# A change to a kernel

A Trainium2 kernel in raw Bass. Each change is traced through the code before it is run; then its result is given, and at the end why.

## The inputs

From the reference program:

~~~python
D_MODEL = 1024
BATCH = 1
SEQ = 512
DEPTH = 1
DEC_BATCH = 8
DEC_SEQ = 4
PAST_LEN = 2048
PAGE_SIZE = 128
HEAD_DIM = 64
N_MLSTM_HEADS = 8
N_NSA_HEADS = 8
N_KV_HEADS = 2
GQ = N_NSA_HEADS // N_KV_HEADS
MLSTM_W = N_MLSTM_HEADS * HEAD_DIM
NSA_W = N_NSA_HEADS * HEAD_DIM
MIX_WIDTH = MLSTM_W + NSA_W
KV_W = N_KV_HEADS * HEAD_DIM
MLSTM_CHUNK = 64
MLSTM_CONV = 4
CMP_BLOCK = 32
SEL_BLOCK = 64
SEL_TOPK = 16
WINDOW = 512
NSA_QBLOCK = 64
N_BUCKETS = 32
MAX_DISTANCE = 128
D_FF = 2688
FFN_CONV = 3
ALPHA = (2.0 * DEPTH) ** 0.25
BETA = (8.0 * DEPTH) ** -0.25
LN_EPS = 1e-5
IN_SIZES = (2 * MLSTM_W, MLSTM_W, MLSTM_W, N_MLSTM_HEADS, N_MLSTM_HEADS,
            NSA_W, KV_W, KV_W, KV_W, KV_W, KV_W, KV_W, 3 * N_NSA_HEADS)
IN_WIDTH = sum(IN_SIZES)
kernel_name = "hymba_mlstm_nsa_convffn_decode_step"
~~~

The reference program's inputs, by name, type and shape:

~~~text
x_prompt: float32 [1, 512, 1024]
x_sample: float32 [8, 4, 1024]
cache_nsa_kv: float32 [160, 128, 4, 2, 64]
cache_win_kv: float32 [8, 512, 2, 2, 64]
state_mlstm_c: float32 [8, 8, 64, 64]
state_mlstm_n: float32 [8, 8, 64]
state_mlstm_m: float32 [8, 8]
state_mlstm_conv: float32 [8, 3, 1024]
state_ffn_conv: float32 [8, 2, 5376]
page_table: int32 [8, 16]
w_in: float32 [1024, 3368]
b_in: float32 [3368]
mlstm_conv_w: float32 [4, 1024]
mlstm_conv_b: float32 [1024]
mlstm_norm_w: float32 [512]
nsa_pool_w: float32 [2, 32, 2]
rel_bias: float32 [32, 8]
w_out: float32 [1024, 1024]
ln1_w: float32 [1024]
ln1_b: float32 [1024]
w_up: float32 [1024, 5376]
b_up: float32 [5376]
ffn_conv_w: float32 [3, 5376]
ffn_conv_b: float32 [5376]
w_down: float32 [2688, 1024]
b_down: float32 [1024]
ln2_w: float32 [1024]
ln2_b: float32 [1024]
~~~

## The kernel

This version passes the check below. Parts that the changes do not touch are left out, as marked.

~~~python
import math
from contextlib import ExitStack
import numpy as np
import concourse.bass as bass
from concourse import mybir
F32 = mybir.dt.float32
F32R = mybir.dt.float32r
I32 = mybir.dt.int32
ALU = mybir.AluOpType
ACT = mybir.ActivationFunctionType
AX = mybir.AxisListType.X
D = 1024
KD = D // 128
T = 512
QT = T // 128
NB, TS = 8, 4
# ... lines 17 to 21 left out
H, HD = 8, 64
# ... lines 23 to 36 left out
PAIRS, LAG = QT * 2 * GQ, 2
# ... lines 38 to 49 left out
Z_MQ, Z_MK, Z_MO, Z_MV = 11, 15, 19, 23
# ... lines 51 to 61 left out
C32, NC32 = table(("trib", 32), ("selend", 32), ("selb", 8), ("bm", 8), ("maskb", 32),
# ... lines 63 to 68 left out
def constants():
# ... lines 70 to 91 left out
    d = {"trib": same & (r[:, None] <= r[None, :]),
         "selend": same & (r[:, None] % 4 == 3),
         "selb": r[:, None] == 4 * np.arange(8)[None, :],
         "bm": r[:, None] // 4 == np.arange(8)[None, :],
# ... lines 96 to 163 left out
def layer(nc, a):
    with ExitStack() as ctx:
# ... lines 166 to 180 left out
        xt, zt, wring, whi_f, mixt, arena = (sb(*t) for t in large("", F32))
# ... lines 182 to 213 left out
        def k32(name):
            n, w = C32[name]
            return c32[:, n:n + w]
# ... lines 217 to 223 left out
        tv = arena[:, 0:2080].rearrange("p (i h c) -> p i h c", i=QT, h=H)
        tk = arena[:, 2080:4640].rearrange("p (i c) -> p i c", i=QT + 1)
        tkv = arena[:, 4640:7200].rearrange("p (i k c) -> p i k c", i=QT + 1, k=4)
# ... lines 227 to 250 left out
        tvs = gfx[0:32, 0:512]
# ... lines 252 to 259 left out
        wvs = zt[0:32, Z_MQ, 0:512]
        wks = zt[0:32, Z_MQ + 1, 0:512]
# ... lines 262 to 326 left out
        x_hi, x_lo, m_hi, m_lo = sem("x_hi"), sem("x_lo"), sem("m_hi"), sem("m_lo")
# ... lines 328 to 343 left out
        sd_in, sd_pe, sd_dve, sd_x, sd_e, sd_at = (sem(n) for n in ("sd_in", "sd_pe", "sd_dve", "sd_x", "sd_e", "sd_at"))
        sd_int, sd_iv, sd_hn, sd_vx, sd_u, sd_cn = (sem(n) for n in ("sd_int", "sd_iv", "sd_hn", "sd_vx", "sd_u", "sd_cn"))
        sd_end, sd_qz, sd_qm, sd_sc, sd_cm = (sem(n) for n in ("sd_end", "sd_qz", "sd_qm", "sd_sc", "sd_cm"))
# ... lines 347 to 395 left out
        def bc(ap, n):
            return ap.unsqueeze(len(ap.shape)).broadcast_to(list(ap.shape) + [n])
# ... lines 398 to 437 left out
        def mixed_low(dve, n):
            hi, f, lo = mix_piece(n)
            dve.wait_ge(m_hi, n + 1)
            low(dve, lo, f, hi).then_inc(m_lo, 1)
# ... lines 442 to 517 left out
        def _(sp):
# ... lines 519 to 566 left out
            sp.wait_ge(ml_s, QT)
            sp.dma_start(n0, a["n0"]).then_inc(sd_in, 16)
            sp.wait_ge(ml_ce, QT)
            sp.dma_start(a["out_c_p"], carried[:, QT % 2]).then_inc(st_cp, 16)
# ... lines 571 to 574 left out
            sp.wait_ge(sd_dve, 4)
            sp.dma_start(a["out_m_s"], s32[:, 24:32]).then_inc(stored, 16)
            load_weights(I_OUT + RING)
            sp.wait_ge(sd_end, 2)
            sp.dma_start(a["out_n_s"], n0).then_inc(st_n, 16)
            load_weights(I_OUT + RING + 1)
            sp.wait_ge(sd_cn, 4)
            sp.dma_start(a["out_c_s"], ctv).then_inc(st_cs, 16)
            load_weights(I_OUT + RING + 2)
            sp.wait_ge(st_cs, 16)
            sp.dma_start(hf, a["hf"]).then_inc(consts, 16)
            for i in range(I_OUT + RING + 3, len(ITEMS)):
                load_weights(i)
                if i == I_UP + RING:
                    sp.wait_ge(stored, 64)
                b = i - I_UP - RING
                if 0 <= b < NB:
                    sp.dma_start(a["out_win_s"][b], a["win"][b, TS:, :]).then_inc(stored, 16)
            sp.wait_ge(f_last, UP)
            sp.dma_start(a["out_fconv"], fc).then_inc(stored, 16)
            for m in range(KD):
                sp.wait_ge(ln_y, m + 1)
                sp.dma_start(a["out_y"][:, m, :], xt[:, m, :]).then_inc(stored, 16)
            sp.wait_ge(stored, 16 * (5 + NB + KD))
            for s in (st_cp, st_n, st_cs):
                sp.wait_ge(s, 16)
        @block.gpsimd
        def _(pool):
            pool.memset(uq[:, :, 0:3], 0.0).then_inc(prep, 1)
            pool.memset(ga[:, 0:T], 1.0).then_inc(prep, 1)
            pool.memset(gl[:, :], 0.0).then_inc(gl_set, 1)
            pool.wait_ge(gl_set, 1)
            pool.memset(gl[32:40, :], 1.0)
            pool.memset(gl[96:104, :], 1.0).then_inc(gl_set, 1)
            pool.wait_ge(gl_set, 2)
            pool.memset(qb, 0.0).then_inc(nd_z, 1)
            issued = [0]
            pool.wait_ge(xin[KD // 2 - 1], 16)
            for i in range(-SG, 0):
                stream_keys(pool, mybir.EngineType.Pool, 1, 0, i)
                issued[0] += 1
            pool.wait_ge(consts, NCONST)
            for n in range(ZT):
                for _, (g, i, h) in HALVES[n]:
                    stream(pool, mybir.EngineType.Pool, 1, issued, g, i, h)
            pool.wait_ge(nd_s, SETS * GROUPS)
            pool.memset(rows, 0.0).then_inc(gl_set, 1)
            pool.wait_ge(gl_set, 3)
            for s in range(2):
                for q in range(2):
                    pool.tensor_copy(by_block(rows[64 * q:64 * q + 8, s]),
                                     bc(by_head(ident[0:8, 0:8])[:, q], 128)).then_inc(ml_rc, 1)
            pool.wait_ge(g_rdy, 1)
            pool.tensor_copy(gl[64:72, 0:T], gi[:, 0:T]).then_inc(ml_rc, 1)
            pool.wait_ge(ml_rc, 5)
            def masked_rows(c):
                if c >= 2:
                    pool.wait_ge(ml_d, c - 1)
                    pool.wait_ge(ml_wv, c + 1)
                for q in range(2):
                    last = pool.tensor_tensor(by_block(rows[64 * q + 32:64 * q + 40, c % 2]),
                                              gm_neg[:, 128 * c:128 * c + 128].unsqueeze(1).broadcast_to([8, 4, 128]),
                                              bc(by_head(ident[32:40, 32:40])[:, q], 128), ALU.mult)
                last.then_inc(ml_r, 1)
                pool.wait_ge(ml_r, c + 1)
            for c in range(2):
                masked_rows(c)
            pool.wait_ge(w_used, ZT)
            pool.memset(tv[:, :, :, HD:HD + 1], 1.0).then_inc(prep, 1)
            pool.memset(scp, 0.0).then_inc(prep, 1)
            pool.wait_ge(g_em, 1)
            pool.wait_ge(prep, 3)
            pool.wait_ge(tok_k_ev, 2 * (QT + 1))
            pool.wait_ge(stored, 16 * 3)
            for i in range(QT):
                pool.wait_ge(tok_v_ev, i + 1)
                pool.tensor_tensor(wv[:, i, :, :], tv[:, i, :, :], bc(emp[:, 64 + 8 * i:72 + 8 * i], HD + 1),
                                   ALU.mult).then_inc(ml_wv, 1)
                if i >= 2:
# ... lines 654 to 659 stand in the diff
            for t in range(4):
                c3 = ctv[:, t, :].rearrange("p (b e) -> p b e", b=NB)
                pool.tensor_tensor(c3, c3, bc(scb[:, 8 * t:8 * t + 8], HD), ALU.mult).then_inc(sd_cm, 1)
            pool.wait_ge(sd_end, 2)
            pool.wait_ge(consts, NCONST + 16)
            pool.memset(uf[:, :, 0:2], 0.0).then_inc(prep, 1)
            for n in range(UP):
                pool.wait_ge(f_u, n + 1)
                pool.tensor_copy(fc[:, n, 0:2], uf[:, n % 4, 512:514])
                pool.tensor_copy(fc[:, n, 2:18].rearrange("p (b t) -> p b t", b=NB),
                                 by_sequence(uf, n, 6)[:, :, 4:6]).then_inc(f_last, 1)
        @block.scalar
        def _(act):
            def link(ins):
                step(act, "act", ins)
            act.dma_start(col[:, :], a["cols"]).then_inc(consts, 16)
            def x_high(k):
                act.wait_ge(xin[k // 2], 16)
                high(act, arena_hi[:, k, :], xt[:, k, :]).then_inc(x_hi, 1)
            for k in range(2):
                x_high(k)
            split_hi(act, 0)
            for k in range(2, KD):
                x_high(k)
            split_hi(act, 1)
            def silu(n):
                act.wait_ge(conv_done, n + 1)
                t = tq[:, n % 2, :]
                act.activation(zt[:, Z_MQ + n, 0:T], t[:, 0:T], ACT.Silu)
                act.activation(zt[:, Z_MQ + n, T:NT].rearrange("p (b t) -> p b t", b=NB),
                               by_sequence(tq, n, 7)[:, :, 0:TS], ACT.Silu).then_inc(silu_done, 1)
            def conv_rows(m):
                n = Z_MQ + m
                if m == 0:
                    act.wait_ge(prep, 1)
                if m >= 2:
                    act.wait_ge(conv_done, m - 1)
                u = uq[:, m % 2, :]
                us = u[:, 515:571].rearrange("p (b t) -> p b t", b=NB)
                act.activation(us[:, :, 0:3], hm[:, m, :].rearrange("p (b t) -> p b t", b=NB), ACT.Copy)
                act.activation(u[:, 3:515].rearrange("p (c t) -> p c t", c=2), q4[n % 2][:, :, 0:HALF],
                               ACT.Identity, bias=vec("b_in", n))
                act.activation(us[:, :, 3:7], q4[n % 2][:, 1, HALF:HALF + NS].rearrange("p (b t) -> p b t", b=NB),
                               ACT.Identity, bias=vec("b_in", n)).then_inc(z_act, 1)
            def sigmoid_rows(n):
                if n == Z_G:
                    dst, src, b = gsig[:, :], q4[n % 2][G_N:G_N + 24], vec("b_in", n, G_N, G_N + 24)
                else:
                    dst, src, b = zt[:, n, :], q4[n % 2], vec("b_in", n)
                act.activation(dst[:, 0:T].rearrange("p (c t) -> p c t", c=2), src[:, :, 0:HALF],
                               ACT.Sigmoid, bias=b)
                act.activation(dst[:, T:NT], src[:, 1, HALF:HALF + NS], ACT.Sigmoid, bias=b).then_inc(z_act, 1)
            def bundle(*name):
                act.wait_ge(nd_t, BUNDLE[name] + 1)
                return bank[5 + TURN[name] % 2]
            def keys_t(g, i):
                t, n = bundle("keys", g, i), SETS * g + (i + SG) // SG
                if n >= 1:
                    act.wait_ge(nd_s, n)
                act.activation(skt[i % SG], t, ACT.Copy).then_inc(nd_te, 1)
            def new_scores(g):
                t = bundle("new_scores", g)
                if g >= 1:
                    act.wait_ge(rel_out, 16)
                    act.wait_ge(nw_p, g)
                act.activation(score[:, g, PAST:SCW], t[:, 0:32], ACT.Copy)
                act.activation(sw[:, 512:544], t[:, 32:64], ACT.Copy).then_inc(nd_te, 1)
            def new_values():
                t = bundle("new_values")
                act.activation(vnt.rearrange("p k c -> p (k c)"), t[0:32, 0:256], ACT.Copy).then_inc(nd_te, 1)
            def compressed(p):
                act.wait_ge(pg_used, SG * PAGES * (p + 1))
                c = bank[4].rearrange("p (s e c) -> p s e c", s=SG, e=2)
                act.activation(craw, c[:, :, 0, :].unsqueeze(2).broadcast_to([128, SG, 2, HD]), ACT.Copy)
# ... lines 734 to 797 left out
            for n in range(ZT):
# ... lines 799 to 820 left out
                if TAIL - H <= n < TAIL:
                    act.wait_ge(rel_out, 16)
                    h = n - TAIL + H
                    act.dma_start(relrow.ap()[h], relone.ap()[h].unsqueeze(0).broadcast_to([128, NREL])).then_inc(rel_out, 16)
# ... lines 825 to 832 left out
            def token_columns(i):
                n = 128 if i < QT else NS
                act.wait_ge(tok_t, 3 * i + 2)
                act.activation(tk[0:n, i, :], bank[3][0:n, :], ACT.Copy, scale=QS).then_inc(tok_k_ev, 1)
# ... lines 837 to 861 left out
            for m in range(PAIRS + LAG):
# ... lines 863 to 869 left out
                if 2 < m < 4 * QT + 2 and m % 4 == 3:
# ... lines 871 to 880 left out
                if m == 20:
                    act.wait_ge(ml_s, QT)
# ... lines 883 to 889 left out
            act.wait_ge(ml_n, QT)
            act.activation(var[:, :], var[:, :], ACT.Sqrt, bias=epsc[:, :], scale=1.0 / HD).then_inc(ml_sd, 1)
            act.wait_ge(np_mx, QT)
# ... lines 893 to 900 left out
            act.wait_ge(sd_pe, 5)
# ... lines 902 to 905 left out
            act.wait_ge(sd_end, 1)
# ... lines 907 to 994 left out
            for c in range(QT):
# ... lines 996 to 1005 left out
        def _(dve):
# ... lines 1007 to 1056 left out
            def gate_maxima():
# ... lines 1058 to 1060 left out
                dve.tensor_tensor(ga[:, 512:544].rearrange("p (c h) -> p c h", h=H), bc(gm[:, 127:T:128], H),
                                  ident[0:8, 0:8].unsqueeze(1).broadcast_to([8, QT, H]), ALU.mult)
# ... lines 1063 to 1074 left out
            def table_rows():
# ... lines 1076 to 1082 left out
                for g in range(GROUPS):
                    dve.tensor_tensor(biasn[:, g, :].rearrange("p (b t) -> p b t", b=NB),
                                      bank[4][:, 0:TS].unsqueeze(1).broadcast_to([128, NB, TS]),
                                      k128("maskn")[:, 32 * g:32 * g + 32].rearrange("p (b t) -> p b t", b=NB), ALU.add)
                dve.tensor_copy(biasc, bank[4][:, 4:68])
            def sample_queries():
# ... lines 1089 to 1096 left out
                link(dve.tensor_tensor(gtmp.rearrange("p (n h) -> p n h", h=H),
                                       bank[7][:, 0:48].rearrange("p (n h) -> p n h", h=H),
                                       k128("headmask").unsqueeze(1).broadcast_to([128, 6, H]), ALU.mult))
# ... lines 1100 to 1148 left out
            def select(p):
# ... lines 1150 to 1157 left out
                for u in range(QUADS):
                    s3 = score[:, p, 512 * u:512 * u + 512].rearrange("p (n c) -> p n c", n=8)
                    dve.tensor_tensor_reduce(out=s3, in0=s3, in1=bc(left[:, 8 * u:8 * u + 8], PAST // NBLK), scale=1.0,
# ... lines 1161 to 1234 left out
            def token_columns(i):
                dve.wait_ge(tok_t, 3 * i + 1)
                if i < QT:
                    dve.tensor_copy(tv[:, i, :, 0:HD], bank[2].rearrange("p (h c) -> p h c", h=H)).then_inc(tok_v_ev, 1)
                else:
                    dve.tensor_copy(tvs, bank[2][0:NS, :]).then_inc(tok_v_ev, 1)
            def cmp_scores(i):
# ... lines 1242 to 1253 left out
                dve.tensor_tensor(v, v, bc(cmx, n), ALU.subtract).then_inc(np_cx, 1)
            def cmp_probs(i):
# ... lines 1256 to 1261 left out
                dve.tensor_tensor(v, v, bc(gsc, 4 * i + 4), ALU.mult).then_inc(np_cp, 1)
# ... lines 1263 to 1287 left out
            def decay(c):
                dve.wait_ge(ml_d, c + 1)
                dve.tensor_tensor(by_block(wx), by_block(q4[1].rearrange("p b c -> p (b c)")),
                                  causal.unsqueeze(1).broadcast_to([128, H, 128]), ALU.min).then_inc(ml_x, 1)
            def by_token_row(c0, n, t):
                return q4[1][:, :, c0:c0 + n].rearrange("p q (t e) -> p q t e", t=t)
            def carry(c):
# ... lines 1295 to 1300 left out
                link(dve.tensor_tensor(comb, by_token_row(0, 260, 4), bc(by_head(emp[:, 96 + 8 * c:104 + 8 * c]), HD + 1),
                                       ALU.mult))
                link(dve.tensor_tensor(made, kept, bc(rescale[:, 4 * c:4 * c + 4].rearrange("p (b t) -> p b t", b=2), HD + 1),
# ... lines 1304 to 1310 left out
            def divided(c):
# ... lines 1312 to 1323 left out
                ins = dve.tensor_tensor(hv, num[:, :, :, 0:HD], bc(r, HD), ALU.mult)
# ... lines 1325 to 1329 left out
            def centred_heads(c):
                hv, s8 = hc[:, c, :, :], s4[:, 0:8]
                link(dve.tensor_reduce(s8, hv, AX, ALU.add))
                link(dve.scalar_tensor_tensor(out=hv, in0=bc(s8, HD), scalar=-1.0 / HD, in1=hv,
# ... lines 1334 to 1344 left out
            for g in range(GROUPS):
                dve.tensor_copy(mixt[:, 4:8, T + 16 * g:T + 16 * g + 16], mixd[:, g])
            dve.wait_ge(prep, 3)
            dve.wait_ge(tb_in, 16)
            for m in range(PAIRS + 2):
                i, c = m // 8, m % 8
                if c == 3 and i >= 1:
                    mixed(i - 1)
                if m < PAIRS:
                    logits(m)
                if 1 <= m <= PAIRS:
                    gated(m - 1)
                if m < 2:
                    for n in ((0, 1, 2), (3, 4))[m]:
                        token_columns(n)
                if m == 2:
                    dve.wait_ge(np_kv, 1)
                    dve.tensor_tensor(vblk, bank[7][:, 0:HD].unsqueeze(1).broadcast_to([128, H, HD]),
                                      bc(k128("hblk"), HD), ALU.mult).then_inc(np_kvs, 1)
                if m < PAIRS and c == 4:
                    cmp_scores(i)
                if m < PAIRS and c == 6:
                    cmp_probs(i)
                if 2 <= m < 4 * QT + 2:
                    mlstm[(m - 2) % 4]((m - 2) // 4)
                if 6 <= m < 4 * QT + 6 and m % 4 == 2:
                    centred_heads((m - 6) // 4)
                if 6 <= m < 4 * QT + 6 and m % 4 == 3:
                    head_variance((m - 7) // 4)
                if m == 21:
                    mixed_low(dve, 0)
                if m in (23, 25):
                    out_split_lo(dve, (m - 23) // 2)
                if m == 29:
                    mixed_low(dve, 1)
            dve.wait_ge(sd_qz, 1)
            dve.tensor_copy(qm[:, :, :, 0:TS], zt[:, Z_MQ:Z_MQ + 4, T:NT].rearrange("p t (b q) -> p t b q", b=NB)) \
                .then_inc(sd_qm, 1)
            mixed(QT - 1)
            dve.wait_ge(ml_sd, 1)
            link(dve.reciprocal(var[:, :], var[:, :]))
            dve.tensor_tensor(hc[:, :, :, :].rearrange("p j h d -> p (j h) d"),
                              hc[:, :, :, :].rearrange("p j h d -> p (j h) d"), bc(var[:, :], HD),
                              ALU.mult).then_inc(ml_hn, 1)
            mixed_low(dve, 2)
            for t in range(4):
                dve.wait_ge(ml_t, t + 1)
                dve.scalar_tensor_tensor(out=mixt[:, t, 0:T], in0=bank[4 + t % 2], scalar=vec("norm_w", t),
                                         in1=zt[:, Z_MO + t, 0:T], op0=ALU.mult, op1=ALU.mult).then_inc(ml_mx, 1)
            s = lambda c: s32[:, 8 * c:8 * c + 8]
            F_, G_, M_, MT, X1, X3, X4, XN, WI, WKE, SCE, EM, DN, QN, T1, VS = (s(c) for c in range(16))
            dve.wait_ge(sd_pe, 1)
            link(dve.tensor_copy(F_, bank[7][0:32, 0:8]))
            link(dve.tensor_tensor(G_, gcol[0:32, 72:80], F_, ALU.subtract))
            g3 = gd.rearrange("p (h s) -> p h s", h=H)
            w3 = gmk.rearrange("p (h s) -> p h s", h=H)
            dve.tensor_tensor(g3, bc(G_, 32), ident[0:32, 0:32].unsqueeze(1).broadcast_to([32, 8, 32]),
                              ALU.mult).then_inc(sd_dve, 1)
            dve.wait_ge(sd_pe, 2)
            link(dve.tensor_tensor(w3, bank[7][0:32, 64:320].rearrange("p (h s) -> p h s", h=H),
                                   k32("maskb").unsqueeze(1).broadcast_to([32, 8, 32]), ALU.add))
            link(dve.tensor_reduce(M_, w3, AX, ALU.max))
            dve.tensor_tensor(M_, M_, m0, ALU.max).then_inc(sd_dve, 1)
            dve.wait_ge(sd_dve, 2)
            dve.tensor_tensor(w3, w3, bc(M_, 32), ALU.subtract).then_inc(sd_x, 1)
            link(dve.tensor_tensor(MT, F_, M_, ALU.add))
            dve.tensor_tensor(X1, m0, M_, ALU.subtract)
            dve.tensor_scalar(XN, MT, -1.0, None, ALU.mult)
            dve.wait_ge(sd_pe, 4)
            dve.tensor_tensor(X3, G_, bank[7][0:32, 8:16], ALU.subtract)
            dve.tensor_tensor(X4, m0, bank[7][0:32, 8:16], ALU.subtract).then_inc(sd_x, 1)
            dve.wait_ge(sd_e, 1)
            dve.wait_ge(sd_pe, 3)
# ... lines 1418 to 1429 stand in the diff
                dve.tensor_tensor(vexp[:, h % 4, :].rearrange("p (b e) -> p b e", b=NB),
                                  wvs[:, HD * h:HD * h + HD].unsqueeze(1).broadcast_to([32, NB, HD]),
                                  bc(k32("bm"), HD), ALU.mult).then_inc(sd_vx, 1)
            dve.tensor_reduce(DN, aa.rearrange("p (h s) -> p h s", h=H), AX, ALU.add)
            q8 = tmp[:, 0, :].rearrange("p (h b) -> p h b", h=H)
            link(dve.tensor_tensor(q8, bank[5][0:32, 256:320].rearrange("p (h b) -> p h b", h=H),
                                   k32("bm").unsqueeze(1).broadcast_to([32, 8, 8]), ALU.mult))
# ... lines 1437 to 1444 stand in the diff
                wi = WI.rearrange("p (t c) -> p c t", c=2)[:, c]
                dve.tensor_tensor(out, bank[1 - c][0:32, 256 * c:256 * c + 256].rearrange("p (t d) -> p t d", t=4), bc(wi, HD),
                                  ALU.mult).then_inc(sd_iv, 1)
            dve.wait_ge(sd_iv, 2)
            dve.wait_ge(sd_pe, 6)
            link(dve.tensor_tensor(hcs, inter, bank[6][0:32, :].rearrange("p (h d) -> p h d", h=H), ALU.add))
            dve.wait_ge(sd_dve, 5)
            link(dve.tensor_scalar(T1, DN, -1.0, None, ALU.mult))
            link(dve.tensor_tensor(T1, T1, DN, ALU.max))
            link(dve.tensor_tensor(T1, T1, EM, ALU.max))
            link(dve.reciprocal(T1, T1))
            link(dve.tensor_tensor(hcs, hcs, bc(T1, HD), ALU.mult))
            link(dve.tensor_reduce(T1, hcs, AX, ALU.add))
            link(dve.scalar_tensor_tensor(out=hcs, in0=bc(T1, HD), scalar=-1.0 / HD, in1=hcs,
# ... lines 1459 to 1464 stand in the diff
                dve.tensor_copy(scb[p].rearrange("p (t b) -> p t b", t=4),
                                bank[7][p, 320:384].rearrange("p (t c b) -> p c t b", t=4, c=2)[:, c]).then_inc(sd_sc, 1)
            link(dve.tensor_copy(sc8[:, :], bank[7][0:8, 384:392]))
# ... lines 1468 to 1487 stand in the diff
                dve.wait_ge(sd_u, 2 * t + 2)
                dve.tensor_tensor(ctv[:, t, :], ctv[:, t, :], bank[6 + t % 2], ALU.add).then_inc(sd_cn, 1)
            def residual(base, m):
                t = xt[:, m, :]
                if base == 0:
                    if m == 0:
                        dve.wait_ge(xin2, 16 * KD)
                    else:
                        link(dve.scalar_tensor_tensor(out=t, in0=t, scalar=ALPHA, in1=norm_rows[0][0], op0=ALU.mult,
                                                      op1=ALU.subtract))
                else:
                    link(dve.tensor_tensor(t, raw_lo[:, m, 0:NT].bitcast(F32), raw_hi[:, m, 0:NT].bitcast(F32), ALU.add))
                    link(dve.tensor_tensor(t, t, rstd, ALU.mult))
                    link(dve.scalar_tensor_tensor(out=t, in0=mean, scalar=vec("ln1_w", m), in1=t, op0=ALU.mult,
                                                  op1=ALU.subtract))
                    link(dve.tensor_scalar(t, t, -ALPHA, var[:, m:m + 1], ALU.mult, ALU.add))
                    if m >= 1:
                        link(dve.tensor_tensor(t, t, norm_rows[1][0], ALU.subtract))
            def added(base, m):
                dve.wait_ge(w_used, I_OUT + m + 1 if base == 0 else I_DOWN + DOWN_PARTS * (m + 1))
                t = xt[:, m, :]
                t2, p = t[:, 0:T].rearrange("p (c t) -> p c t", c=2), q4[(m + 1) % 2]
                if base == 0 and m == 0:
                    dve.scalar_tensor_tensor(out=t2, in0=t2, scalar=ALPHA, in1=p[:, :, 0:HALF], op0=ALU.mult, op1=ALU.add)
                    dve.scalar_tensor_tensor(out=t[:, T:NT], in0=t[:, T:NT], scalar=ALPHA, in1=p[:, 1, HALF:HALF + NS],
                                             op0=ALU.mult, op1=ALU.add).then_inc(ln_d, 1)
                else:
                    dve.tensor_tensor(t2, t2, p[:, :, 0:HALF], ALU.add)
                    dve.tensor_tensor(t[:, T:NT], t[:, T:NT], p[:, 1, HALF:HALF + NS], ALU.add).then_inc(ln_d, 1)
            def first_shifted(base):
                dve.wait_ge(ln_act, act_stat(base // KD, "shift"))
                dve.wait_ge(ln_d, unshifted(base // KD))
                dve.tensor_tensor(xt[:, 0, :], xt[:, 0, :], norm_rows[base // KD][0], ALU.subtract).then_inc(ln_d, 1)
                dve.wait_ge(ln_d, shifted_rows(base // KD, 0))
            def sums(base, m):
                dve.wait_ge(ln_d, shifted_rows(base // KD, m))
                total = norm_rows[base // KD][1]
                link(dve.tensor_tensor(total, total, xt[:, m, :], ALU.add))
            def sums_of_squares(base, m):
                dve.wait_ge(ln_q, base + m + 1)
                squares, sq_m = norm_rows[base // KD][2:4]
                dve.tensor_tensor(squares, squares, sq_m, ALU.add).then_inc(ln_a, 1)
                dve.wait_ge(ln_a, (KD - 1) * (base // KD) + m)
            def raw_low(m):
                dve.wait_ge(rw_hi, m + 1 if m == 0 else m + 2)
                dve.scalar_tensor_tensor(out=raw_lo[:, m, 0:NT], in0=xt[:, m, :], scalar=vec("ln1_w", m),
                                         in1=raw_hi[:, m, 0:NT].bitcast(F32), op0=ALU.mult,
                                         op1=ALU.subtract).then_inc(rw_lo, 1)
            def variance(n):
                dve.wait_ge(ln_pe, pe_stat(n, "tokens"))
                link(dve.tensor_copy(var[:, 8:13], bank[6][:, 0:5]))
                link(dve.tensor_tensor(var[:, 8:13], var[:, 8:13], var[:, 8:13], ALU.mult))
                dve.tensor_tensor(tok5[:, :], bank[7][:, 0:5], var[:, 8:13], ALU.subtract).then_inc(ln_dve, 1)
            def inverse(n):
                dve.wait_ge(ln_act, act_stat(n, "root"))
                if n == 1:
                    dve.reciprocal(tok5[:, :], tok5[:, :]).then_inc(ln_dve, 1)
                    return
                link(dve.reciprocal(tok5[:, :], tok5[:, :]))
                dg = scaled[0]
                dve.tensor_tensor(by_block(dg[:, 0:T]), ident.unsqueeze(1).broadcast_to([128, 4, 128]),
                                  bc(tok5[:, 0:4], 128), ALU.mult)
                dve.tensor_tensor(dg[:, T:NT], ident[:, 128 - NS:128], tok5[:, 4:5].broadcast_to([128, NS]),
                                  ALU.mult).then_inc(ln_dve, 1)
            for m in range(KD):
                if m == 1:
                    first_shifted(0)
                    link(dve.tensor_copy(norm_rows[0][1], xt[:, 0, :]))
                    dve.wait_ge(rw_hi, 2)
                    for c, name in ((NT, "ln1_w"), (NT + 1, "ln1_b")):
                        low(dve, raw_lo[:, :, c], col[:, COL[name][0]:COL[name][0] + KD], raw_hi[:, :, c])
                    raw_low(0)
# ... lines 1560 to 1660 left out
        def _(pe):
# ... lines 1662 to 1791 left out
            def outputs_compressed(p):
                copied("importance", p)
                for s in range(SG):
                    output(s, ptc, vcs[:, s, :].unsqueeze(1).broadcast_to([128, NG, HD]))
# ... lines 1796 to 1872 left out
            for n in range(ZT):
# ... lines 1874 to 1884 left out
                def gates_turned():
                    pe.wait_ge(rel_sb, 1)
                    pe.wait_ge(g_rdy, 1)
                    for i in range(QT):
# ... lines 1889 to 1895 left out
                    for i in range(QT + 1):
                        c = 128 if i < QT else NS
                        mm = pe.transpose(b6[0:c, 96 + 24 * i:120 + 24 * i], gsig[:, 128 * i:128 * i + c], ident[0:24, 0:24])
                    mm.then_inc(g_tr, 1)
                if n == 5:
                    pe.wait_ge(g_col, 1)
                    for g in range(GROUPS):
                        mm = pe.matmul(bank[7][:, 24 * g:24 * g + 24], k32("rowsel")[:, 128 * g:128 * g + 128],
# ... lines 1904 to 1916 left out
            def unused_products(b, n):
                for _ in range(n):
                    pe.matmul(bank[b], xt_r[:, KD - 1, 104:232], xt_r[:, KD - 1, 232:488].unsqueeze(1).broadcast_to([128, 2, 256]), start=True, stop=True)
            def token_columns(i):
                n = 128 if i < QT else NS
# ... lines 1922 to 1929 left out
            def cmp_keys_and_values():
                pe.wait_ge(tok_v_ev, QT + 1)
                pe.wait_ge(tok_k_ev, 2 * QT + 2)
                pe.wait_ge(g_col, 1)
                for i in range(QT):
                    for g in range(NG):
                        p = slice(64 * g, 64 * g + 64)
                        pe.matmul(b6[p, 4 * i:4 * i + 4], tkv[:, i, 0, p], wkey[:, g, :], start=True, stop=True)
                        mm = pe.matmul(b7[p, 0:HD], wrep[:, g, 16 - 4 * i:80 - 4 * i], tkv[:, i, 1, p], start=(i == 0), stop=(i == QT - 1))
# ... lines 1939 to 1998 left out
            def exponents(c):
# ... lines 2000 to 2002 left out
                else:
                    pe.wait_ge(tok_v_ev, QT + 1)
                    pe.wait_ge(tok_k_ev, 2 * QT + 2)
# ... lines 2006 to 2009 left out
            def states(c):
                pe.wait_ge(ml_x, c + 1)
                pe.wait_ge(ml_wv, c + 1)
                for t in range(4):
                    for q in range(2):
                        h, at = 2 * t + q, 260 + 65 * (t % 2)
                        mm = pe.matmul(bank[2 + t // 2][64 * q:64 * q + 64, at:at + 65], tk[:, c, HD * h:HD * h + HD],
# ... lines 2017 to 2040 left out
            def out_products(m, ks, c):
                cols = (slice(0, HALF), slice(HALF, NT))[c]
                out = q4[(m + 1) % 2][:, c, 0:cols.stop - cols.start]
                for k in ks:
                    wh = out_whi[m][k // 4][:, 128 * (k % 4):128 * (k % 4) + 128]
                    wl = wring_r[:, (I_OUT + m) % RING, 128 * k:128 * k + 128]
                    hi, lo = mix_hi[1 - k // 4][:, k % 4, cols], mixt_lo[:, (k + 4) % KD, cols]
                    for n, (w, x) in enumerate(((wh, hi), (wh, lo), (wl, hi))):
                        mm = pe.matmul(out, w, x, start=(k == 0 and n == 0), stop=(k == KD - 1 and n == 2),
                                       skip_group_check=True)
                return mm
            mlstm = (exponents, states, scores, values)
            for m in range(PAIRS + LAG + 1):
                i, c = m // 8, m % 8
                if m == 27:
                    pe.wait_ge(m_lo, 1)
                    pe.wait_ge(w_lo, I_OUT + 1)
                if m in (27, 28):
                    out_products(0, (2 * m - 54, 2 * m - 53), 0)
# ... lines 2060 to 2062 left out
                if m > PAIRS:
                    out_products(1, (2 * (m - PAIRS) - 2, 2 * (m - PAIRS) - 1), 0)
                if m < PAIRS:
                    scores_n(m)
                if m == 0:
                    for n in range(3):
                        token_columns(n)
                if m == 1:
                    for n in range(3, QT + 1):
                        unused_products(4, (3, 9)[n - 3])
                        token_columns(n)
                    unused_products(4, 3)
                    cmp_keys_and_values()
                if 2 <= m < 4 * QT + 2:
                    mlstm[(m - 2) % 4]((m - 2) // 4)
                if m >= 8 and c == 2:
                    cmp_values(i - 1)
                if m >= LAG + 1:
                    values_n(m - LAG - 1)
                if LAG <= m < PAIRS + LAG:
                    transposed(m - LAG)
                if m < PAIRS and c == 3:
                    cmp_scores(i)
                if m < PAIRS and c == 7:
                    cmp_transposed(i)
            half = lambda h: slice(64 * (h % 2), 64 * (h % 2) + 64)
            pe.wait_ge(sd_qm, 1)
            pe.wait_ge(sd_in, 48)
            for t in range(4):
                for b in range(NB):
                    for c in range(2):
                        at = 256 * c + HD * t
                        mm = pe.matmul(bank[1 - c][0:32, at:at + HD],
                                       qm[half(c), t].rearrange("p b x -> p (b x)")[:, 32 * b:32 * b + 32],
                                       ctv[half(c), t, HD * b:HD * b + HD], start=(c == 0 and t == 0 and b == 0),
                                       stop=(b == NB - 1), skip_group_check=True)
                        if t == 3 and b == NB - 1:
                            mm.then_inc(sd_int, 1)
            pe.wait_ge(np_mx, QT)
            pe.wait_ge(ml_hn, 1)
            pe.wait_ge(np_te, NG * PAIRS)
            for t in range(4):
                if t >= 2:
                    pe.wait_ge(ml_mx, t - 1)
                for j in range(QT):
                    mm = pe.transpose(bank[4 + t % 2][:, 128 * j:128 * j + 128],
                                      hc[:, j, 2 * t:2 * t + 2, :].rearrange("p h d -> p (h d)"), ident)
                mm.then_inc(ml_t, 1)
            b7, b5, b4 = bank[7], bank[5], bank[4]
            pe.matmul(b7[0:32, 0:8], k32("trib"), gcol[0:32, 80:88], start=True, stop=True).then_inc(sd_pe, 1)
            pe.wait_ge(m_lo, 3)
            out_products(0, range(4), 1)
            pe.wait_ge(sd_dve, 1)
            pe.matmul(b7[0:32, 64:320], ones[0:32, 0:32], gd, start=True, stop=True).then_inc(sd_pe, 1)
            pe.wait_ge(ml_n, QT)
            pe.wait_ge(ml_mx, 4)
            pe.wait_ge(sd_in, 48)
            for h in (0, 2, 4, 6, 1, 3, 5, 7):
                if h == 1:
                    step(pe, "pe", mm)
                q = zt[half(h), Z_MQ + h // 2, T:NT]
                pe.matmul(b5[0:32, 32 * h:32 * h + 32], q, zt[half(h), Z_MK + h // 2, T:NT], start=True, stop=True)
                mm = pe.matmul(b5[0:32, 256 + 8 * h:264 + 8 * h], q, ntv[half(h), h // 2, :], start=True, stop=True)
            mm.then_inc(sd_pe, 1)
            pe.wait_ge(sd_dve, 2)
            pe.matmul(b7[0:32, 8:16], k32("selend"), s32[:, 16:24], start=True, stop=True).then_inc(sd_pe, 1)
            pe.wait_ge(sd_dve, 3)
            for h in range(H):
                mm = pe.transpose(b4[0:32, 32 * h:32 * h + 32], aa[:, 32 * h:32 * h + 32], ident[0:32, 0:32])
            mm.then_inc(sd_pe, 1)
            pe.wait_ge(sd_at, 1)
            for h in range(H):
                mm = pe.matmul(b6[0:32, HD * h:HD * h + HD], at_sb[:, 32 * h:32 * h + 32],
                               tvs[:, HD * h:HD * h + HD], start=True, stop=True)
            mm.then_inc(sd_pe, 1)
# ... lines 2138 to 2145 stand in the diff
                if t >= 2:
                    pe.wait_ge(sd_cn, t - 1)
                pe.matmul(bank[6 + t % 2][half(h), :], tk[0:32, QT, HD * h:HD * h + HD], vexp[:, h % 4, :],
                          start=True, stop=True).then_inc(sd_u, 1)
            def decode_rows():
                pe.wait_ge(sd_hn, 2)
                for t in range(4):
                    mm = pe.transpose(b4[:, 32 * t:32 * t + 32], hcs[:, 2 * t:2 * t + 2, :].rearrange("p h d -> p (h d)"),
                                      ident[0:32, 0:32])
                mm.then_inc(sd_pe, 1)
            def average(src, out, first=True, last=True):
                pe.matmul(out[:, 0, 0:HALF], avg, src[:, 0:HALF], start=first, stop=last)
                return pe.matmul(out[:, 1, 0:HALF + NS], avg, src[:, HALF:NT], start=first, stop=last)
            def token_means(src, out, first=True, last=True):
                for j, t in enumerate((0, 128, 256, 384, NT - 128)):
                    mm = pe.matmul(out[:, j:j + 1], src[:, t:t + 128], avg[:, 0:1], start=(first and j == 0), stop=last,
                                   skip_group_check=True)
                return mm
            def first_mean(n):
                pe.wait_ge(ln_d, unshifted(n))
                average(xt[:, 0, :], q4[2]).then_inc(ln_pe, 1)
            def means():
                pe.wait_ge(ln_a, KD - 1)
                token_means(norm_rows[0][1], bank[6])
                average(norm_rows[0][1], q4[2]).then_inc(ln_pe, 1)
                token_means(norm_rows[0][2], bank[7]).then_inc(ln_pe, 1)
            def spread(n):
                if n == 0:
                    pe.wait_ge(ln_dve, 2)
                else:
                    pe.wait_ge(ln_act, 7)
                pe.matmul(bank[6], ones, scaled[0][:, 0:T], start=True, stop=True)
                pe.matmul(bank[7][:, 0:NS], ones, scaled[0][:, T:NT], start=True, stop=True).then_inc(ln_pe, 1)
            def first_tiles():
                pe.wait_ge(m_lo, 7)
                out_products(0, range(4, KD), 0)
                pe.wait_ge(sd_iv, 2)
                out_products(1, range(4, KD), 0)
# ... lines 2184 to 2196 stand in the diff
                state_update(5)
            def out_tile(m):
                if m == 2:
                    pe.wait_ge(ln_d, unshifted(0))
                if m >= 3:
                    pe.wait_ge(ln_d, shifted_rows(0, m - 2))
                project(q4[(m + 1) % 2], I_OUT + m, 1, lambda n: mix_hi[1 - n // 4][:, n % 4, :], lambda n: mixt_lo[:, (n + 4) % KD, :],
                        KD, None, [(3, state_update, (6,)), (3, state_update, (7,))] if m == 2 else ())
            def down_tile(m):
                if m == 2:
                    pe.wait_ge(ln_d, unshifted(1))
                elif m >= 3:
                    pe.wait_ge(ln_d, shifted_rows(1, m - 2))
                else:
                    pe.wait_ge(f_u, UP - 1 + m)
                project(q4[(m + 1) % 2], I_DOWN + DOWN_PARTS * m, DOWN_PARTS, f_hi_of, by_k(zt_lo), KP,
                        f_lo if m == 0 else None, [(3, first_mean, (1,))] if m == 1 else ())
            first_tiles()
            for m in range(2, KD):
                out_tile(m)
            for n in range(UP):
                if n < 2:
                    pe.wait_ge(ln_d, shifted_rows(0, KD - 2 + n))
                else:
                    pe.wait_ge(f_u, n - 1)
                project(q4[(n + 1) % 2], I_UP + n, 1, by_k(raw_hi), by_k(raw_lo), KD, rw_lo if n == 0 else None,
                        {0: [(4, means, ())], 1: [(2, spread, (0,))]}.get(n, ()), NT + 2)
            for m in range(KD):
                down_tile(m)
            pe.wait_ge(ln_a, 2 * KD - 3)
            total, squares = norm_rows[1][1:3]
            average(total, q4[2], last=False).then_inc(ln_pe, 1)
            pe.wait_ge(ln_d, shifted_rows(1, KD - 1))
            average(xt[:, KD - 1, :], q4[2], first=False).then_inc(ln_pe, 1)
            pe.wait_ge(ln_a, 2 * KD - 2)
            token_means(total, bank[6])
            pe.wait_ge(ln_a, 2 * KD - 1)
            token_means(squares, bank[7]).then_inc(ln_pe, 1)
            spread(1)
def feature_columns():
    groups = [2 * 512, 512, 512, 8, 8, 512] + [128] * 6 + [24]
    start = np.cumsum([0] + groups)
    qk, v, o, i, f, nq = start[0:6]
    gates = [-1] * 128
    gates[G_I:G_I + 8] = range(i, i + 8)
    gates[G_F:G_F + 8] = range(f, f + 8)
    gates[G_N:G_N + 24] = range(start[12], start[12] + 24)
    tiles = [gates]
    tiles += [[nq + HD * (g * GQ + j) + d for g in range(NG) for d in range(HD)] for j in range(GQ)]
    ck, cv, sk, sv, wk, wv = start[6:12]
    tiles += [list(range(c, c + 128)) for c in (sk, wk, sv, wv, ck, cv)]
    tiles += [list(range(qk + 128 * n, qk + 128 * n + 128)) for n in range(8)]
    tiles += [list(range(o + 128 * n, o + 128 * n + 128)) for n in range(4)]
    tiles += [list(range(v + 128 * n, v + 128 * n + 128)) for n in range(4)]
    return np.array(tiles)
def take(w, tiles):
    out = np.zeros(w.shape[:-1] + tiles.shape, w.dtype)
    out[..., tiles >= 0] = w[..., tiles[tiles >= 0]]
    return out
def pieces(w, kt):
    k, n, _ = w.shape
    w = w.reshape(k // (128 * kt), kt, 128, n, 128).transpose(3, 0, 2, 1, 4)
    return np.ascontiguousarray(w.reshape(-1, 128, kt * 128))
def columns(v):
    return v.reshape(-1, 128).T
def lay_out(i):
    f = np.float32
    g = {k: np.asarray(v) for k, v in i.items()}
    o = {}
    x = np.concatenate([g["x_prompt"].reshape(T, D), g["x_sample"].reshape(NS, D)], 0)
    o["xt"] = x.T.reshape(KD, 128, NT).transpose(1, 0, 2)
    tiles = feature_columns()
    up = np.array([[128 * (n // 2) + 128 * FT * (n % 2) + c for c in range(128)] for n in range(UP)])
# ... lines 2270 to 2341 left out
~~~

## The check

Each version is built for the chip and then run in the instruction-level simulator with its race detector on. The run must end, and the outputs must be finite and agree with the reference within bounds. A version can fail by a data race, a semaphore race, a deadlock, NaN or inf, wrong values, a read of memory that it has not written, or a refusal by the build. The simulator fills memory that was never written with NaN and refuses most reads of bytes that still belong to an earlier tile. The race detector takes semaphore waits and drains, with what follows from them, as order. Queue order serves between TensorE's matmuls and transposes, except in the row-tile case below; on another engine it does not order a compute instruction's write after an earlier compute instruction's read, whatever the distance. It also counts as data races, when nothing orders them, two engines on one PSUM bank and 32-partition quadrant, reads included; two matmuls from different row tiles of one tiling mode into one bank and quadrant; and two Pool instructions in which different Q7 cores both read or both write the same 16 partitions, the cores being counted from each operand's start partition. A wait on an engine's compute instruction covers its earlier compute instructions. Most reads of SBUF or PSUM bytes last written under another tensor's name are refused, padding included.

## Change 1, to the kernel above

~~~diff
--- before.py
+++ after.py
@@ -654,6 +654,9 @@
                     masked_rows(i)
             pool.wait_ge(np_s, PAIRS)
             pool.memset(qm, 0.0).then_inc(sd_qz, 1)
+            pool.wait_ge(m_lo, 3)
+            for n in range(3, 7):
+                mixed_low(pool, n)
             pool.wait_ge(sd_sc, 2)
             pool.wait_ge(sd_in, 48)
             pool.wait_ge(sd_int, 2)
@@ -1418,12 +1421,7 @@
             dve.scalar_tensor_tensor(out=aa, in0=bank[5][0:32, 0:256], scalar=QS, in1=gmk,
                                      op0=ALU.mult, op1=ALU.mult).then_inc(sd_dve, 1)
             dve.tensor_tensor(gd[:, 0:64].rearrange("p (h b) -> p h b", h=H), bc(SCE, NB),
-                              k32("selb").unsqueeze(1).broadcast_to([32, H, NB]), ALU.mult)
-            dve.tensor_tensor(wvs.rearrange("p (h d) -> p h d", h=H), tvs.rearrange("p (h d) -> p h d", h=H),
-                              bc(WKE, HD), ALU.mult)
-            dve.tensor_tensor(wks.rearrange("p (h d) -> p h d", h=H), tk[0:32, QT, :].rearrange("p (h d) -> p h d", h=H),
-                              bc(WKE, HD), ALU.mult).then_inc(sd_dve, 1)
-            dve.wait_ge(sd_dve, 4)
+                              k32("selb").unsqueeze(1).broadcast_to([32, H, NB]), ALU.mult).then_inc(sd_dve, 1)
             def expand(h):
                 if h >= 4:
                     dve.wait_ge(sd_u, h - 3)
@@ -1437,8 +1435,6 @@
             link(dve.tensor_reduce(QN, q8, AX, ALU.add))
             link(dve.tensor_tensor(QN, QN, WI, ALU.mult))
             dve.tensor_tensor(DN, DN, QN, ALU.add).then_inc(sd_dve, 1)
-            for n in range(3, 7):
-                mixed_low(dve, n)
             for c in range(2):
                 dve.wait_ge(sd_int, c + 1)
                 out = inter.rearrange("p (t c) d -> p c t d", c=2)[:, c]
@@ -1459,6 +1455,10 @@
                                           op0=ALU.mult, op1=ALU.add))
             link(dve.tensor_tensor(sqs, hcs, hcs, ALU.mult))
             dve.tensor_reduce(VS, sqs, AX, ALU.add).then_inc(sd_hn, 1)
+            dve.tensor_tensor(wvs.rearrange("p (h d) -> p h d", h=H), tvs.rearrange("p (h d) -> p h d", h=H),
+                              bc(WKE, HD), ALU.mult)
+            dve.tensor_tensor(wks.rearrange("p (h d) -> p h d", h=H), tk[0:32, QT, :].rearrange("p (h d) -> p h d", h=H),
+                              bc(WKE, HD), ALU.mult).then_inc(sd_dve, 1)
             dve.wait_ge(sd_pe, 7)
             for c in range(2):
                 p = slice(64 * c, 64 * c + 64)
@@ -1468,20 +1468,22 @@
             dve.wait_ge(sd_at, 2)
             link(dve.reciprocal(VS, VS))
             dve.tensor_tensor(hcs, hcs, bc(VS, HD), ALU.mult).then_inc(sd_hn, 1)
-            dve.wait_ge(sd_pe, 9)
+            dve.wait_ge(sd_pe, 8)
             for t in range(4):
                 last = dve.scalar_tensor_tensor(out=mixt[:, t, T:NT], in0=bank[4][:, 32 * t:32 * t + 32],
                                                 scalar=vec("norm_w", t), in1=zt[:, Z_MO + t, T:NT],
                                                 op0=ALU.mult, op1=ALU.mult)
             last.then_inc(sd_end, 1)
+            dve.wait_ge(m_lo, 7)
             mixed_low(dve, 7)
+            dve.wait_ge(sd_dve, 6)
             split_lo(dve, I_OUT + 2)
             for h in range(4):
                 expand(h)
             dve.wait_ge(sd_in, 48)
             n3 = n0.rearrange("p (h d) -> p h d", h=H)
             link(dve.tensor_tensor(n3, n3, bc(sc8[:, :], HD), ALU.mult))
-            dve.wait_ge(sd_pe, 8)
+            dve.wait_ge(sd_pe, 9)
             dve.tensor_tensor(n3, n3, bank[5][0:8, :].rearrange("p (h d) -> p h d", h=H), ALU.add).then_inc(sd_end, 1)
             def state_added(t):
                 dve.wait_ge(sd_cm, t + 1)
@@ -2138,8 +2140,6 @@
             pe.wait_ge(sd_dve, 4)
             pe.matmul(b7[:, 320:384], ones[0:32, :], gd[:, 0:64], start=True, stop=True)
             pe.matmul(b7[0:8, 384:392], k32("selb"), s32[:, 80:88], start=True, stop=True).then_inc(sd_pe, 1)
-            pe.wait_ge(sd_dve, 5)
-            pe.matmul(b5[0:8, :], k32("bm"), wks, start=True, stop=True).then_inc(sd_pe, 1)
             def state_update(h):
                 t = h // 2
                 pe.wait_ge(sd_vx, h + 1)
@@ -2184,13 +2184,15 @@
                 decode_rows()
                 pe.wait_ge(m_lo, KD)
                 out_products(0, range(4, KD), 1).then_inc(w_used, 1)
+                pe.wait_ge(sd_dve, 6)
+                pe.matmul(b5[0:8, :], k32("bm"), wks, start=True, stop=True).then_inc(sd_pe, 1)
+                out_products(1, range(4), 1)
                 state_update(0)
                 state_update(1)
-                pe.wait_ge(sd_end, 2)
-                out_products(1, range(4), 1)
                 state_update(2)
                 state_update(3)
                 out_products(1, (4, 5), 1)
+                pe.wait_ge(sd_end, 2)
                 first_mean(0)
                 out_products(1, (6, 7), 1).then_inc(w_used, 1)
                 state_update(4)
~~~

### Trace

1. The diff, in order.
 - Pool: after the `qm` memset, `wait_ge(m_lo, 3)`, then `mixed_low(pool, n)` for n=3..6 (SBUF pieces, `m_hi`, `m_lo`).
 - DVE: `sd_dve` increment 4 moves from the `wks` write to the `gd[:, 0:64]` write; the `wvs` and `wks` writes leave, and `dve.wait_ge(sd_dve, 4)` goes with them.
 - DVE: `mixed_low(dve, 3..6)` is removed.
 - DVE: the `wvs`/`wks` writes return after the `VS` reduce, as increment 6.
 - DVE: the wait before the decode `mixt` writes becomes `sd_pe` 8, and the one before the `n3` add becomes 9; new waits are `m_lo` 7 and `sd_dve` 6.
 - PE: the `bm`/`wks` product into bank 5 moves behind `decode_rows` and waits for `sd_dve` 6; `wait_ge(sd_end, 2)` moves down to just before `first_mean(0)`.

2. `m_lo` now has two incrementing engines. DVE supplies 1, 2 and 3 through `mixed_low(dve, 0..2)`. Pool waits for 3, then supplies 4 to 7. DVE waits for 7 before `mixed_low(dve, 7)` supplies 8. Could PE's `wait_ge(m_lo, 3)` be met by a Pool increment? No: Pool's first follows value 3. Waits for 7 and 8 are likewise met in one way. The body of `low` and the pieces of `mix_piece` are left out; each call still has `wait_ge(m_hi, n + 1)` before reading.

3. Does the Pool move make a cycle? Pool at n=6 needs `m_hi` 7. The printed producers of prompt `mixt` rows are the DVE `ml_mx` writes, which precede the whole decode block. Nothing printed there needs Pool's later `sd_cm`. DVE's `m_lo` 7 wait comes after `sd_sc`, so Pool can proceed to the `scb` multiply. No cycle appears.

4. `sd_dve` by value:
 - 1: the first `gd` write.
 - 2: `M_`.
 - 3: `aa`.
 - 4: `gd[:, 0:64]`.
 - 5: `DN`.
 - 6: `wks`.

 PE's wait for 4 feeds a product reading `gd`, which is covered. SP's wait for 4 stores `MT`, linked earlier. DVE's `wait_ge(sd_dve, 5)` before `T1` still means `DN`. The new wait for 6 precedes `expand(0)`, so `wvs`, issued before `wks` on the same engine, is covered.

5. `sd_pe` by value: 7 is the `selb` product, 8 `decode_rows`, 9 the `bm` product. DVE waits 7 before `scb`, 8 before reading `bank[4]`, 9 before reading `bank[5][0:8]`. These agree with PE's new order. For the wait at 9, PE needs `sd_dve` 6 and `m_lo` 8, both produced by DVE earlier, so there is no cycle.

6. Banks. The `bm` product overwrites bank 5, whose `aa` and `q8` readers are DVE instructions earlier than increment 6, so PE's wait covers them. If `q4[2]` holds bank 5, `first_mean(0)` still follows `sd_end` 2, hence DVE's read. `state_update(0..3)` needs `sd_vx` 1 to 4, and `expand(0..3)` skips the `sd_u` wait since h<4. `state_update(4)` waits for `sd_cn` 1, after `sd_end` 2 on DVE. This part closes.

7. The removed wait: what else did it cover? Before the change, DVE ran `aa` (increment 3), `gd`, `wvs`, `wks` (increment 4), then `wait_ge(sd_dve, 4)`, then `dve.tensor_reduce(DN, aa.rearrange(...), AX, ALU.add)`. A wait on increment 4 covers earlier DVE instructions, so it ordered the `aa` write before that read.

8. After the change the executed DVE stream is `scalar_tensor_tensor(out=aa, ...).then_inc(sd_dve, 1)`, `tensor_tensor(gd[:, 0:64], ...).then_inc(sd_dve, 1)`, then `tensor_reduce(DN, aa, ...)`. Between them stands only `def expand(h)`, whose body runs later, at the `for h in range(4)` loop. Does some other wait intervene? `wait_ge(sd_e, 1)` and `wait_ge(sd_pe, 3)` stand before `aa` is written. The first link comes with `q8`, after the reduce. PE's `sd_dve` 3 wait orders PE's transposes, not DVE.

9. Can the queue serve instead? The Trainium skill's Vector page states that the DRAIN after an op does not make a same-engine read-after-write safe and that a semaphore is needed. It also reports that one intervening op removed the staleness on silicon, and `gd` is such an op; but the detector counts waits and drains as order, and there is none. All 256 columns of `aa` on 32 partitions are read with nothing ordering the write.

10. Weighing: the counters, banks and Pool hand-over close on the printed lines. The `aa` write and the `DN` reduce on DVE are unordered on every schedule, early in the decode block. The forecast is a data race on `aa`.

Verdict before the run: it fails with a data race (chance of passing: 6 in 100).

### Result

The version failed with a data race.

~~~text
RaceCondition: Single-core race (core 0)
READ(arena) without proper synchronization with prior op WRITE(arena) which is DVE instruction #631, but this READ is only synchronized with DVE instructions through #630.
Prior Instruction I-7196 : DVE TensorScalarPtr wait:S[sd_pe]>=3 out=[dt.float32@arena_set+9300:[[11296, 32], [1, 256]]] in=[dt.float32@q2_set+512:[[1024, 32], [1, 256]], 0.125, dt.float32@arena_set+10580:[[11296, 32], [1, 256]]] op0=AluOpType.mult reverse0=False op1=AluOpType.mult reverse1=False apply_transpose=False is_tensor_scalar_addr=False is_scalar_tensor_tensor=True is_tensor_tensor_scan=False negate_second_output=False  update:S[sd_dve]++1
Current Instruction I-7198 : DVE TensorReduce out=[dt.float32@zt_set+1792:[[14688, 32], [1, 8]]] in=[dt.float32@arena_set+9300:[[11296, 32], [32, 8], [1, 32]]] op=AluOpType.add axis=AxisListType.X 
~~~

## Trying a fix

Steps 7 to 10 already found this fault. The message's prior I-7196, DVE instruction #631, is the `aa` write; I-7198 is the `DN` reduce, synchronized only through #630. The repair returns the `sd_dve` 4 wait before that reduce, where increment 4 now covers both `aa` and `gd`.

~~~diff
--- before.py
+++ after.py
@@ -1429,4 +1429,5 @@
                                   wvs[:, HD * h:HD * h + HD].unsqueeze(1).broadcast_to([32, NB, HD]),
                                   bc(k32("bm"), HD), ALU.mult).then_inc(sd_vx, 1)
+            dve.wait_ge(sd_dve, 4)
             dve.tensor_reduce(DN, aa.rearrange("p (h s) -> p h s", h=H), AX, ALU.add)
             q8 = tmp[:, 0, :].rearrange("p (h b) -> p h b", h=H)
~~~

Increment 4 is on the `gd[:, 0:64]` write just issued by DVE after `aa`, so the wait can always be met and orders the `DN` read. No count changes. The moved `wvs` and `wks` writes keep their wait at 6, and PE's waits at 8 and 9 agree with its order. The remaining risk is a hidden overlap in left-out buffers: `tvs` now lives longer, and Pool runs `low` on pieces 3 to 6. That risk is moderate. Chance of passing: 77 in 100.

The patched version passed the check.

The pass confirms that the restored wait closes the `aa` to `DN` pair and that no further fault shows; it was not run on a chip. It cures the fault, keeping the Pool hand-over and the moved products. A wait for `sd_dve` 3 would already cover `aa`; 4 also holds the reduce behind `gd`. The forecast's "PE's waits at 8 and 9" are DVE's waits on `sd_pe`. Its overlap risk concerned left-out lines.

## Why change 1 failed

The check's own rule decides the case: it takes waits and drains as order, and a wait on an engine's compute instruction covers its earlier compute instructions, while position in the DVE queue alone does not order a read after a write. Before the change, `dve.wait_ge(sd_dve, 4)` behind the `wks` write gave that cover.

For a chip, the Trainium skill's Vector page says the drain after an operation does not make a same-engine read-after-write safe, but reports that one intervening DVE operation removed the staleness. The `gd` write is such an operation, so harm there is unclear.

The trace in hindsight. The forecast before the first run was right. Steps 7 to 9 decided it, and they hold: the removed wait had a second use, no other wait intervenes, and the queue does not order the pair. Steps 2 and 3 rested partly on left-out lines, the body of `low` and `mix_piece`, and step 6 on a conditional about `q4[2]`. The patched version keeps the Pool hand-over and the moved products and passes, so the simulator finds no fault in them; that settles nothing about a chip.

To carry over. When a change removes or moves a wait, list every earlier read and write that the wait also covered, and look for a later access that conflicts with one of them and that nothing else orders, here the `DN` reduce, which reads `aa` after the write.
